# A change to a kernel

A Trainium2 kernel in raw Bass. Each change is traced through the code before it is run; then its result is given, and at the end why.

## The inputs

From the reference program:

~~~python
D_MODEL = 1024
BATCH = 1
SEQ = 512
DEPTH = 1
HG_HEADS = 8
HG_DK = 128
HG_DV = D_MODEL // HG_HEADS
HG_KWIDTH = HG_HEADS * HG_DK
HG_VWIDTH = HG_HEADS * HG_DV
HG_CHUNK = 64
AT_Q_HEADS = 16
AT_KV_HEADS = 4
AT_HEAD_DIM = D_MODEL // AT_Q_HEADS
AT_GROUP = AT_Q_HEADS // AT_KV_HEADS
WINDOW = 128
AT_BLOCK = WINDOW
AT_QWIDTH = AT_Q_HEADS * AT_HEAD_DIM
AT_KVWIDTH = AT_KV_HEADS * AT_HEAD_DIM
N_EXPERTS = 32
TOP_K = 4
D_FF_EXPERT = D_MODEL
SWIGLU_LIMIT = 7.0
SWIGLU_ALPHA = 1.702
MOE_BLOCK = 128
NORM_EPS = 1e-5
IN_SIZES = (HG_KWIDTH, HG_KWIDTH, HG_KWIDTH, HG_VWIDTH, HG_VWIDTH, AT_QWIDTH, AT_KVWIDTH, AT_KVWIDTH, D_MODEL, D_MODEL)
IN_WIDTH = sum(IN_SIZES)
IN_SPLITS = tuple(int(c) for c in np.cumsum(IN_SIZES)[:-1])
kernel_name = 'hybrid_hgrn2_swa_moe_encoder_block'
_drawn_inputs = setup_inputs
def setup_inputs(seed: int = 0) -> dict:
    key = jax.random.key(seed)
    ks = jax.random.split(key, 16)
    f32 = jnp.float32
    def nrm(k, shape, scale):
        return scale * jax.random.normal(k, shape, f32)
    x = jax.random.normal(ks[0], (BATCH, SEQ, D_MODEL), f32)
    norm_mix_gain = 1.0 + nrm(ks[1], (DEPTH, D_MODEL), 0.01)
    w_in = nrm(ks[2], (DEPTH, D_MODEL, IN_WIDTH), D_MODEL ** -0.5)
    hg_lb_fwd = nrm(ks[3], (DEPTH + 1, HG_KWIDTH), 0.1)
    hg_lb_bwd = nrm(ks[4], (DEPTH + 1, HG_KWIDTH), 0.1)
    hg_norm_gain = 1.0 + nrm(ks[5], (DEPTH, HG_DV), 0.01)
    attn_sink = nrm(ks[6], (DEPTH, AT_Q_HEADS), 0.5)
    w_out = nrm(ks[7], (DEPTH, D_MODEL, D_MODEL), D_MODEL ** -0.5)
    norm_ffn_gain = 1.0 + nrm(ks[8], (DEPTH, D_MODEL), 0.01)
    w_router = nrm(ks[9], (DEPTH, D_MODEL, N_EXPERTS), D_MODEL ** -0.5)
    b_router = nrm(ks[10], (DEPTH, N_EXPERTS), 0.01)
    w_up_gate = nrm(ks[11], (DEPTH, N_EXPERTS, D_MODEL, 2 * D_FF_EXPERT), D_MODEL ** -0.5)
    b_up_gate = nrm(ks[12], (DEPTH, N_EXPERTS, 2 * D_FF_EXPERT), 0.01)
    w_down = nrm(ks[13], (DEPTH, N_EXPERTS, D_FF_EXPERT, D_MODEL), D_FF_EXPERT ** -0.5)
    b_down = nrm(ks[14], (DEPTH, N_EXPERTS, D_MODEL), 0.01)
    final_norm_gain = 1.0 + nrm(ks[15], (D_MODEL,), 0.01)
    return {'x': x, 'norm_mix_gain': norm_mix_gain, 'w_in': w_in, 'hg_lb_fwd': hg_lb_fwd,
            'hg_lb_bwd': hg_lb_bwd, 'hg_norm_gain': hg_norm_gain, 'attn_sink': attn_sink,
            'w_out': w_out, 'norm_ffn_gain': norm_ffn_gain, 'w_router': w_router,
            'b_router': b_router, 'w_up_gate': w_up_gate, 'b_up_gate': b_up_gate,
            'w_down': w_down, 'b_down': b_down, 'final_norm_gain': final_norm_gain}
def setup_inputs(seed=0):
    import zlib
    import numpy as np
    out = dict(_drawn_inputs(seed))
    spreads = {}
    factors = {'hg_lb_fwd': 3.345,
     'hg_lb_bwd': 3.364,
     'hg_norm_gain': 2.938,
     'b_up_gate': 8.0,
     'b_down': 8.0,
     'final_norm_gain': 5.719}
    for name, (base, spread) in spreads.items():
        noise = np.random.default_rng([zlib.crc32(name.encode()), seed]).standard_normal(out[name].shape)
        drawn = base * np.exp(spread * noise) if base else spread * noise
        out[name] = __import__('jax').numpy.asarray(drawn.astype(out[name].dtype))
    for name, factor in factors.items():
        out[name] = (out[name] * factor).astype(out[name].dtype)
    return out
~~~

## The kernel

This version passes the check below. Parts that the changes do not touch are left out, as marked.

~~~python
from contextlib import ExitStack
import numpy as np
import concourse.bass as bass
from concourse import mybir
F32, F32R, BF16 = mybir.dt.float32, mybir.dt.float32r, mybir.dt.bfloat16
I32, U32 = mybir.dt.int32, mybir.dt.uint32
ALU, ACT, AX = mybir.AluOpType, mybir.ActivationFunctionType, mybir.AxisListType
P = 128
T, D = 512, 1024
NT, KD = T // P, D // P
NH = 8
CH = 64
NCH = T // CH
QH, KVH, DH = 16, 4, 64
# ... lines 15 to 43 left out
    same = (i[None] // CH) == (s // CH)
# ... lines 45 to 63 left out
def build(nc, x, norm_mix_gain, w_in, hg_lb_fwd, hg_lb_bwd, hg_norm_gain, attn_sink, w_out,
# ... lines 65 to 69 left out
    yd = nc.dram_tensor("yd", [TOPK * T, D], F32, kind="Internal").ap()
    BASE = 16512
    at = [BASE]
    def sb(name, shape, dt=F32):
        size = int(np.prod(shape[1:])) * (2 if dt == BF16 else 4)
        t = nc.alloc_sbuf_tensor_at(name, shape, dt, offset=at[0])
        at[0] += -(-size // 32) * 32
        return t
# ... lines 78 to 87 left out
    xnH = sb("xnH", [P, KD, T], F32R)
    xnL = sb("xnL", [P, KD, T], F32R)
# ... lines 90 to 97 left out
    thF = sb("thF", [P, T]); thB = sb("thB", [P, T])
    qp = sb("qp", [P, T])
    fF = sb("fF", [P, T]); fB = sb("fB", [P, T])
    kF = sb("kF", [P, T]); kB = sb("kB", [P, T])
    qdF = sb("qdF", [P, T]); qdB = sb("qdB", [P, T])
    kiF = sb("kiF", [P, T]); kiB = sb("kiB", [P, T])
    dcF = sb("dcF", [P, NCH]); dcB = sb("dcB", [P, NCH])
    ktF = sb("ktF", [P, NT, P]); ktB = sb("ktB", [P, NT, P])
# ... lines 106 to 112 stand in the diff
    kdup = sb("kdup", [P, KVH, T])
    kcur = sb("kcur", [P, T])
    av = sb("av", [P, NT, KVH * DH])
    vcur = sb("vcur", [P, NT, DH])
    sbuf_s = sb("sbuf_s", [P, 2, 3 * P])
    sbuf_p = sb("sbuf_p", [P, 2, 3 * P])
    pTs = sb("pTs", [P, 2, 3, P])
# ... lines 120 to 127 left out
    at[0] = front_work
    xt = sb("xt", [P, NT, D])
    junk = sb("junk", [P, D])
    at[0] = small_top
# ... lines 132 to 135 left out
    at[0] = max(moe_w_top, front_w_top)
    at[0] = max(at[0], front_work)
# ... lines 138 to 153 left out
    at[0] = mid_top - 3 * D * 4
    ovf = sb("ovf", [P, 4, NE * (NB - 1)])
    at[0] = moe_work
    rT = sb("rT", [P, KD, T])
    at[0] = mid_top
# ... lines 159 to 180 left out
    at[0] = moe_work + 8192
# ... lines 182 to 184 left out
    at[0] = moe_work
# ... lines 186 to 192 left out
    at[0] = small_top + 4 * 2 * FF * 4
    braw = sb("braw", [3 * NE, 3 * D])
    assert at[0] <= small_top + RAW * 2 * FF * 4
    at[0] = small_top
# ... lines 197 to 199 left out
    nc_psum = nc.alloc_psum_tensor("psum", [P, 8 * 512], F32)
    bank = [nc_psum[:, i * 512:(i + 1) * 512] for i in range(8)]
    def sem(name):
        return nc.alloc_semaphore(name)
    def sems(name, n):
        return [sem(f"{name}{i}") for i in range(n)]
    ident = cst[:, K_ID:K_TF]
    eps = cst[:, K_EPS:K_EPS + 1]
    gain_mix = [vecs[:, R_NG + k:R_NG + k + 1] for k in range(KD)]
    def mm3(ps, lh, ll, rh, rl, start, stop):
        nc.tensor.matmul(ps, lh, rh, start=start, stop=False)
        nc.tensor.matmul(ps, lh, rl, start=False, stop=False)
        return nc.tensor.matmul(ps, ll, rh, start=False, stop=stop)
    id_in, eps_in, cst_in, vec_in, bc_in = sem("id_in"), sem("eps_in"), sem("cst_in"), sem("vec_in"), sem("bc_in")
    x_in = sems("x_in", NT)
    fraw_in, wraw_in = sems("fraw_in", 4), sems("wraw_in", RAW)
    kdup_in = sem("kdup_in")
    sq0, sd0, rs0, xn0 = sem("sq0"), sem("sd0"), sem("rs0"), sem("xn0")
    xt_done, xh_done, xl_done = sem("xt_done"), sem("xh_done"), sem("xl_done")
    vecT_done, vec_ready, lb_step, lb_exp = sem("vecT_done"), sem("vec_ready"), sem("lb_step"), sem("lb_exp")
    zeroed = sem("zeroed")
    w_hi, w_lo, proj_done = sem("w_hi"), sem("w_lo"), sem("proj_done")
    kd_ready, av_ready = sem("kd_ready"), sem("av_ready")
    th_ready, f_ready, k_ready, ln_ready, cum_ready = sem("th_ready"), sem("f_ready"), sem("k_ready"), sem("ln_ready"), sem("cum_ready")
# ... lines 224 to 234 stand in the diff
    sq1, sd1, rs1, xr_ready, x2_out = sem("sq1"), sem("sd1"), sem("rs1"), sem("xr_ready"), sems("x2_out", 2)
    b_in, b_step = sem("b_in"), sem("b_step")
    mi_ready, rT_done, rT_ready, wr_in, lg_done, r_step, rexp_ready = sem("mi_ready"), sem("rT_done"), sem("rT_ready"), sem("wr_in"), sem("lg_done"), sem("r_step"), sem("rexp_ready")
    tri_ready, mask_ready, pos_done, place_ready = sem("tri_ready"), sem("mask_ready"), sem("pos_done"), sem("place_ready")
    hot_slot_ready, hot_col_ready, hot_col_p_ready, tabT_done, tab_ready = sem("hot_slot_ready"), sem("hot_col_ready"), sem("hot_col_p_ready"), sem("tabT_done"), sem("tab_ready")
    over_ready, over_out = sem("over_ready"), sem("over_out")
    p_hi, p_lo, p_used = sem("p_hi"), sem("p_lo"), sem("p_used")
    sel_ready = sems("sel_ready", 2)
    ix_ready, xg_in, xg_zero = sem("ix_ready"), sem("xg_in"), sem("xg_zero")
    xT_done, xTh_ready, xTl_ready = sem("xT_done"), sem("xTh_ready"), sem("xTl_ready")
    ucl_ready, sg_ready, act_ready = sem("ucl_ready"), sem("sg_ready"), sem("act_ready")
    aT_done, aTh_ready, aTl_ready = sem("aT_done"), sem("aTh_ready"), sem("aTl_ready")
    y_ready, y_out, experts_done = sem("y_ready"), sem("y_out"), sem("experts_done")
    yk_in, yk_edge, acc_step, sq2, sd2, rs2, fs_ready, fin_p_ready, fin_ready, out_done = sems("yk_in", NT - 2), sems("yk_edge", 2 * TOPK), sem("acc_step"), sem("sq2"), sem("sd2"), sem("rs2"), sem("fs_ready"), sem("fin_p_ready"), sem("fin_ready"), sems("out_done", 2)
    nsink_ready, ixs_ready = sem("nsink_ready"), sem("ixs_ready")
# ... lines 250 to 255 stand in the diff
    block_cols = [C_AQ, C_FF, C_FB, C_Q, C_V, C_G, C_GA, C_GB]
    w_in_t = w_in.rearrange("(k p) n -> p k n", p=P)
    def at_head(fn, eng):
        fn(0, True, False)
        with eng.Fori(1, NH - 1) as h:
            fn(h, False, False)
        fn(NH - 1, False, True)
    POOL_HOT = tuple(range(NT * TOPK - 3, NT * TOPK))
    def first(i):
        return isinstance(i, int) and i == 0
    def wait_split(eng, k, b):
        eng.wait_ge(p_lo, BODY * k + (b + 1))
    def high(act, k, b):
        act.wait_ge(wraw_in[b % RAW], 16 * BODY // RAW * k + 16 * (b // RAW + 1))
        if not (first(k) and b < SPLIT):
            act.wait_ge(p_used, BODY * k + (b + 1 - SPLIT))
        nc.scalar.activation(wH[:, b % SPLIT, :], wraw[:, b % RAW, :], ACT.Copy).then_inc(p_hi, 1)
    def up_at(i, over=False):
        return (i, 4) if over or first(i) else (i, 0)
# ... lines 275 to 293 left out
    with nc.Block() as block:
        @block.sync
        def _(sp):
# ... lines 297 to 304 left out
            def load_block(slot, col, free):
                src = w_in_t[:, :, bass.ds(col, P)] if not isinstance(col, int) else w_in_t[:, :, col:col + P]
# ... lines 307 to 309 left out
                sp.dma_start(fraw[:, slot, :, :], src).then_inc(fraw_in[slot], 16)
            for b, col in enumerate((C_AK, C_AK + P, C_AV, C_AV + P)):
                load_block(b, col, None)
            sp.dma_start(gainq[:, :], hg_norm_gain.to_broadcast([P, P])).then_inc(bc_in, 16)
            sp.dma_start(sinkb[:, :], attn_sink.to_broadcast([P, QH])).then_inc(bc_in, 16)
# ... lines 315 to 321 left out
            sp.wait_ge(w_lo, PRE_B + 8 * NH)
            sp.wait_ge(proj_done, PRE_G + 8 * NH)
            d_src0 = w_out.rearrange("(q k p) n -> q p k n", p=P, k=2)
            def load_piece(k, b, src):
# ... lines 326 to 329 left out
                sp.dma_start(wraw[:, b % RAW, :] if len(src.shape) == 2 else
                             wraw[:, b % RAW, :].rearrange("p (k n) -> p k n", k=2), src).then_inc(wraw_in[b % RAW], 16)
# ... lines 332 to 340 left out
            sp.wait_ge(mg_ready, NH)
            for j in range(NT):
                sp.dma_start(hres[:, j, :], x[0, j * P:(j + 1) * P, :]).then_inc(h_in, 16)
            sp.dma_start(ngain[:, :], norm_ffn_gain.to_broadcast([P, D])).then_inc(gains_in, 16)
            sp.dma_start(wr[:, :, :], w_router[0].rearrange("(k p) n -> p k n", p=P)).then_inc(wr_in, 16)
            sp.dma_start(brb[:, :], b_router.to_broadcast([P, NE])).then_inc(wr_in, 16)
            sp.dma_start(fgain[:, :], final_norm_gain.rearrange("(a n) -> a n", a=1).to_broadcast([P, D])).then_inc(gains_in, 16)
# ... lines 348 to 392 left out
        def _(pe):
# ... lines 394 to 397 left out
            for k in range(KD):
                for j in range(NT):
                    if k == 0:
                        pe.wait_ge(xn0, j + 1)
                    last = nc.tensor.transpose(bank[k][:, j * P:(j + 1) * P], xt[:, j, k * P:(k + 1) * P], ident)
# ... lines 403 to 413 left out
            def project_tokens(g, j, nblk, ready, bank_sem, bank_n):
                pe.wait_ge(w_lo, ready)
                pe.wait_ge(bank_sem, bank_n)
                ps = bank[g % 2][:, 0:nblk * P].rearrange("p (b n) -> p b n", b=nblk)
                tok = slice(j * P, (j + 1) * P)
                for k in range(KD):
                    last = mm3(ps, xnH[:, k, tok], xnL[:, k, tok], tsH[:, k, 0:nblk, :], tsL[:, k, 0:nblk, :],
                               k == 0, k == KD - 1)
                last.then_inc(proj_done, 1)
            project_cols(0, 0, True, 1, None, None)
            project_cols(1, 1, False, 2, None, None)
            for j, (s_, n_) in enumerate(((kd_ready, 2), (kd_ready, 4), (av_ready, 1), (av_ready, 2))):
                project_tokens(2 + j, j, 2, 4, s_, n_)
# ... lines 427 to 452 stand in the diff
                        for qd, S, has in ((qdF, SF, n > 0), (qdB, SB, n < NCH - 1)):
                            if has:
                                last = nc.tensor.matmul(half, qd[:, tok], S[:, n, :], start=False, stop=True,
                                                        skip_group_check=True)
                last.then_inc(o_done, 1)
            def scores(h, us):
                if us[0] == 0:
                    pe.wait_ge(aq_ready, h + 1)
                    pe.wait_ge(kcur_ready, h + 1)
                for u in us:
                    n, a = UNITS[u]
                    if u >= 2:
                        pe.wait_ge(s_ready, 8 * h + (u - 1))
                    elif not first(h):
                        pe.wait_ge(st_ready, 14 * (h - 1) + 1)
                    tiles, c0 = span(n)
                    half = slice(a * DH, (a + 1) * DH)
                    nc.tensor.matmul(bank[4 + a][:, 0:len(tiles) * P], aqT[half, n * P:(n + 1) * P],
                                     kcur[half, tiles[0] * P:(tiles[-1] + 1) * P], start=True, stop=True).then_inc(s_done, 1)
            def turn(h, us):
                for u in us:
                    n, a = UNITS[u]
                    tiles, _ = span(n)
                    pe.wait_ge(p_ready, 8 * h + u + 1)
                    if u >= 2:
                        pe.wait_ge(pT_ready, 8 * h + (u - 1))
                    elif not first(h):
                        pe.wait_ge(kt_ready, 2 * h)
                        pe.wait_ge(sc_ready, 2 * h)
                    for i in range(len(tiles)):
# ... lines 483 to 500 stand in the diff
                if d == 0:
                    pe.wait_ge(pT_ready, 8 * h + 8)
                else:
                    pe.wait_ge(kt_ready, 2 * h + 1)
                for j in range(NT):
                    last = nc.tensor.transpose(bank[2][:, j * P:(j + 1) * P], ki[:, j * P:(j + 1) * P], ident)
# ... lines 507 to 515 stand in the diff
                if is_first:
                    project_cols(0, 0, False, pb + 1, av_ready, 3)
                else:
                    project_cols(0, 0, False, pb + 1, ts_free, 4 * h - 1)
                    updates(h - 1)
                project_cols(1, 1, False, pb + 2, av_ready if is_first else ts_free, 4 if is_first else 4 * h)
                scores(h, (0, 1))
                project_cols(2, 0, False, pb + 3, aq_ready, h + 1)
                if not is_first:
# ... lines 525 to 533 left out
                turn(h, (4, 5))
                scores(h, (6, 7))
                project_tokens(5, 1, 4, pb + 8, q_ready, h + 1)
                attend(h, (4, 5))
                turn(h, (6, 7))
                project_tokens(6, 2, 4, pb + 8, ts_free, 4 * h + 1)
# ... lines 540 to 545 stand in the diff
            output(NH - 1)
            def half_piece(kk, n):
                return slice(kk * D + n * 512, kk * D + (n + 1) * 512)
            for k in range(KD):
                b_ = 2 + k % 6
                if k >= 6:
                    pe.wait_ge(ml_done, k - 5)
                elif k == 0:
                    pe.wait_ge(mg_ready, NH)
                for j in range(NT):
                    last = nc.tensor.transpose(bank[b_][:, j * P:(j + 1) * P], merged[:, j, k * P:(k + 1) * P], ident)
# ... lines 557 to 572 left out
            def turn_rows(j):
                pe.wait_ge(xr_ready, j + 1)
                for half in range(2):
                    if j:
                        pe.wait_ge(rT_ready, 2 * (j - 1) + half + 1)
                    for k in range(4 * half, 4 * half + 4):
                        last = nc.tensor.transpose(bank[half][:, (k % 4) * P:(k % 4 + 1) * P], xr[:, j % 2, k * P:(k + 1) * P], ident)
# ... lines 580 to 604 left out
            for t in range(NT):
                nc.tensor.matmul(bank[6][:, (t + 1) * NE:(NT + 1) * NE], tri[:, 1, :],
                                 msk[:, t:t + 1, :].to_broadcast([P, NT - t, NE]), start=False, stop=False,
                                 skip_group_check=True)
# ... lines 609 to 691 left out
        def _(act):
            A = nc.scalar.activation
            act.wait_ge(lb_step, 2)
            A(lbs[:, 2:4, :], lbs[:, 0:2, :], ACT.Exp).then_inc(lb_exp, 1)
            for j in range(NT):
# ... lines 697 to 699 left out
                A(junk[:, :], xt[:, j, :], ACT.Square, accum_out=stat[:, j:j + 1]).then_inc(sq0, 1)
            for j in range(NT):
# ... lines 702 to 704 left out
                A(stat[:, 8 + j:9 + j], stat[:, j:j + 1], ACT.Sqrt, scale=1.0 / D, bias=eps).then_inc(sd0, 1)
            def split_ws(b, slot, raw_slot, raw_n, used):
# ... lines 707 to 709 left out
                A(wsH[:, slot, :, :], fraw[:, raw_slot, :, :], ACT.Copy).then_inc(w_hi, 1)
            def split_ts(b, col, raw_slot, raw_n, used):
# ... lines 712 to 714 left out
                A(tsH[:, :, col, :], fraw[:, raw_slot, :, :], ACT.Copy).then_inc(w_hi, 1)
            split_ws(0, 0, 0, 16, None)
            split_ws(1, 1, 1, 16, None)
            for k in range(KD):
                act.wait_ge(xt_done, k + 1)
                A(xnH[:, k, :], bank[k], ACT.Copy, scale=gain_mix[k]).then_inc(xh_done, 1)
# ... lines 721 to 728 left out
            def exps(h, us):
                for u in us:
                    tiles, _ = span(UNITS[u][0])
                    w = len(tiles) * P
# ... lines 733 to 735 left out
                    elif not first(h):
                        act.wait_ge(pT_done, 8 * h)
                    a = UNITS[u][1]
                    A(sbuf_p[:, a, 0:w], sbuf_s[:, a, 0:w], ACT.Exp, bias=att[:, 8 + u:9 + u], scale=SCALE,
                      accum_out=att[:, 16 + u:17 + u]).then_inc(p_ready, 1)
            def evac_pT(h, us):
                for u in us:
                    tiles, _ = span(UNITS[u][0])
# ... lines 744 to 752 stand in the diff
                act.wait_ge(proj_done, 8 * h + (PRE_G + 4 + j + 1))
                if j == 0 and not first(h):
                    act.wait_ge(att_step, 2 * h)
                A(tht[:, j, :, :], bank[j % 2][:, P:4 * P].rearrange("p (b n) -> p b n", b=3), ACT.Tanh,
                  scale=0.5).then_inc(tht_ready, 1)
            def table_ahead(func, n):
                A(stat[:, 48 + n:49 + n], eps, func)
            def norm_square(h):
                act.wait_ge(o_done, h + 1)
                A(ogt[:, :, :], bank[6].rearrange("p (j v) -> p j v", j=NT), ACT.Square).then_inc(osq_ready, 1)
            def norm_sqrt(h):
                act.wait_ge(oms_ready, h + 1)
                A(orow[:, 4:8], orow[:, 8:12], ACT.Sqrt, scale=1.0 / P, bias=eps).then_inc(osd_ready, 1)
            def exp_cum(h, d):
                cum, qd, ki = ((thF, qdF, kiF), (thB, qdB, kiB))[d]
                act.wait_ge(cum_ready, 2 * h + d + 1)
                A(qd[:, :], cum[:, :], ACT.Exp).then_inc(ec_ready, 1)
                A(ki[:, :], cum[:, :], ACT.Exp, scale=-1.0).then_inc(ec_ready, 1)
            def evac_kT(h, d):
                act.wait_ge(kT_done, 2 * h + d + 1)
# ... lines 773 to 783 stand in the diff
                    split(h, 0)
                    split(h, 1)
                act.wait_ge(proj_done, pg + 1)
                if not is_first:
                    act.wait_ge(s_done, 8 * h)
                A(aqT[:, :], bank[0], ACT.Copy).then_inc(aq_ready, 1)
                split(h, 2)
                act.wait_ge(proj_done, pg + 2)
                if not is_first:
                    act.wait_ge(ec_ready, 4 * h)
                A(thF[:, :], bank[1], ACT.Tanh, scale=0.5).then_inc(th_ready, 1)
# ... lines 795 to 799 left out
                A(thB[:, :], bank[0], ACT.Tanh, scale=0.5).then_inc(th_ready, 1)
                split(h, 6)
                split(h, 7)
                if not is_first:
# ... lines 804 to 806 left out
                if not is_first:
                    norm_sqrt(h - 1)
                act.wait_ge(proj_done, pg + 4)
                if not is_first:
                    act.wait_ge(qk_ready, 4 * h)
                A(qp[:, :], bank[1], ACT.Tanh, scale=0.5).then_inc(th_ready, 1)
# ... lines 813 to 816 left out
                A(fF[:, :], fF[:, :], ACT.Ln).then_inc(ln_ready, 1)
                A(fB[:, :], fB[:, :], ACT.Ln).then_inc(ln_ready, 1)
                token_gates(h, 0)
                if not is_last:
# ... lines 821 to 823 left out
                if not is_first:
                    act.wait_ge(o_done, h)
# ... lines 826 to 828 left out
                if not is_last:
                    split(h + 1, 1)
                evac_pT(h, (6, 7))
                exp_cum(h, 1)
                act.wait_ge(nm_ready, 8 * h + 8)
# ... lines 834 to 844 stand in the diff
            norm_square(NH - 1)
            norm_sqrt(NH - 1)
            for k in range(KD):
                act.wait_ge(mT_done, k + 1)
                A(mTH[:, k, :], bank[2 + k % 6], ACT.Copy).then_inc(mh_done, 1)
            high(act, 0, 3)
            def second_norm(j):
# ... lines 852 to 855 left out
                A(xr[:, j % 2, :], hres[:, j, :], ACT.Square, accum_out=stat[:, 16 + j:17 + j]).then_inc(sq1, 1)
                act.wait_ge(sq1, j + 1)
                A(stat[:, 24 + j:25 + j], stat[:, 16 + j:17 + j], ACT.Sqrt, scale=1.0 / D, bias=eps).then_inc(sd1, 1)
            def rows_turned(j):
                for half in range(2):
                    act.wait_ge(rT_done, 2 * j + half + 1)
                    A(rT[:, 4 * half:4 * half + 4, j * P:(j + 1) * P],
                      bank[half].rearrange("p (k t) -> p k t", k=4), ACT.Copy).then_inc(rT_ready, 1)
# ... lines 864 to 874 left out
            for j in range(NT):
                A(gst[:, j, 0:4], v8[:, j, 0:4], ACT.Exp, bias=gst[:, j, 4:5], accum_out=gst[:, j, 5:6]).then_inc(rexp_ready, 1)
            def x_high(i, last_up):
                for b_ in range(2):
# ... lines 879 to 881 left out
                    A(xTH[:, 4 * b_:4 * b_ + 4, :], bank[6 + b_][:, 0:4 * BLK].rearrange("p (k s) -> p k s", k=4), ACT.Copy).then_inc(xTh_ready, 1)
# ... lines 883 to 889 left out
            def silu(i, over=False):
# ... lines 891 to 893 left out
                A(sg[0:BLK, :], hu[0:BLK, 0:FF], ACT.Silu, scale=ALPHA).then_inc(sg_ready, 1)
            def y_evac(i, over=False):
# ... lines 896 to 898 left out
                A(ysb[0:BLK, :], ybank[0:BLK, :], ACT.Copy).then_inc(y_ready, 1)
# ... lines 900 to 946 left out
            for j in range(NT):
# ... lines 948 to 950 left out
                A(fin[:, j % 2, :], acc[:, j % 2, :], ACT.Square, accum_out=stat[:, 32 + j:33 + j]).then_inc(sq2, 1)
                act.wait_ge(sq2, j + 1)
                A(stat[:, 40 + j:41 + j], stat[:, 32 + j:33 + j], ACT.Sqrt, scale=1.0 / D, bias=eps).then_inc(sd2, 1)
                if j < NT - 1:
                    act.wait_ge(rs2, j + 1)
                    A(fin[:, j % 2, :], acc[:, j % 2, :], ACT.Copy, scale=stat[:, 44 + j:45 + j]).then_inc(fs_ready, 1)
        @block.vector
        def _(dve):
# ... lines 959 to 974 left out
            V.tensor_tensor(lbs[:, 5, :], lbs[:, 2, :], lbs[:, 3, :], ALU.add).then_inc(lb_step, 1)
# ... lines 976 to 980 left out
            for t, (m, a) in ((fa, (-0.5, 0.5)), (fb_, (0.5, 0.5)), (fn, (0.25, -0.25)), (fk, (-0.25, 0.25))):
                V.tensor_scalar(t[:, :], lbs[:, 7, :], m, a, ALU.mult, ALU.add).then_inc(lb_step, 1)
# ... lines 983 to 1002 left out
            for kt_ in range(2):
                dve.wait_ge(proj_done, kt_ + 1)
                V.tensor_copy(kdup[0:DH, 2 * kt_, :], bank[kt_][0:DH, :]).then_inc(kd_ready, 1)
                V.tensor_copy(kdup[DH:P, 2 * kt_ + 1, :], bank[kt_][DH:P, :]).then_inc(kd_ready, 1)
            split(0, 1)
            for j in range(NT):
                dve.wait_ge(proj_done, 2 + j + 1)
                V.tensor_scalar(av[:, j, :], bank[j % 2][:, 0:KVH * DH], 0.5, None, ALU.mult).then_inc(av_ready, 1)
            def states(h, d):
                U, S, dc = ((nc_psum[:, 4 * 512:6 * 512], SF, dcF), (nc_psum[:, 6 * 512:8 * 512], SB, dcB))[d]
                U = U.rearrange("p (n v) -> p n v", n=NCH)
                n0 = 14 * h + 7 * d
                dve.wait_ge(U_done, 2 * h + d + 1)
                if not first(h):
                    dve.wait_ge(o_done, h)
                src, dst = ((0, 7), (1, 8)) if d == 0 else ((1, 8), (0, 7))
                V.tensor_tensor(S[:, dst[0]:dst[1], :], U[:, src[0]:src[1], :],
                                dc[:, src[0]:src[1]].unsqueeze(2).to_broadcast([P, 7, P]), ALU.mult).then_inc(st_ready, 1)
                for s in range(6):
                    n, b = (2 + s, 1 + s) if d == 0 else (5 - s, 6 - s)
                    dve.wait_ge(st_ready, n0 + (s + 1))
                    V.scalar_tensor_tensor(out=S[:, n, :], in0=S[:, b, :], scalar=dc[:, b:b + 1], in1=S[:, n, :],
                                           op0=ALU.mult, op1=ALU.add).then_inc(st_ready, 1)
            def softmax_front(h, us):
                for u in us:
                    n, a = UNITS[u]
                    tiles, c0 = span(n)
                    w = len(tiles) * P
                    dve.wait_ge(s_done, 8 * h + u + 1)
                    if u >= 2:
                        dve.wait_ge(p_ready, 8 * h + (u - 1))
                    elif not first(h):
                        dve.wait_ge(p_ready, 8 * h)
                    V.scalar_tensor_tensor(out=sbuf_s[:, a, 0:w], in0=cst[:, K_REL + c0:K_REL + c0 + w],
                                           scalar=cst[:, bass.ds(2 * h + (K_SL + a), 1)], in1=bank[4 + a][:, 0:w],
                                           op0=ALU.mult, op1=ALU.add).then_inc(s_ready, 1)
                for u in us:
                    n, a = UNITS[u]
                    w = len(span(n)[0]) * P
                    dve.wait_ge(s_ready, 8 * h + u + 1)
                    V.tensor_reduce(att[:, u:u + 1], sbuf_s[:, a, 0:w], AX.X, ALU.max).then_inc(mx_ready, 1)
                for u in us:
                    a = UNITS[u][1]
                    dve.wait_ge(mx_ready, 8 * h + u + 1)
                    if u == 0 and not first(h):
# ... lines 1048 to 1050 left out
            def gate(h, d):
                th, f, k = ((thF, fF, kF), (thB, fB, kB))[d]
                dve.wait_ge(th_ready, 3 * h + d + 1)
                if d == 0 and not first(h):
                    dve.wait_ge(qk_ready, 4 * h)
                col = bass.ds(h + 8 * d, 1)
                V.tensor_scalar(f[:, :], th[:, :], fa[:, col], fb_[:, col], ALU.mult, ALU.add).then_inc(f_ready, 1)
                V.tensor_scalar(k[:, :], th[:, :], fn[:, col], fk[:, col], ALU.mult, ALU.add).then_inc(k_ready, 1)
            def cumulate(h, d):
# ... lines 1060 to 1064 left out
                V.tensor_tensor_scan(th[:, ::step], cst[:, K_KF:K_KB] if d == 0 else cst[:, K_KB:K_REL][:, ::-1],
                                     f[:, ::step], 0.0, ALU.mult, ALU.add).then_inc(cum_ready, 1)
            def chunk_decay(h, d):
                qd, dc, c = ((qdF, dcF, CH - 1), (qdB, dcB, 0))[d]
                dve.wait_ge(ec_ready, 4 * h + 2 * d + 2)
                V.tensor_copy(dc[:, :], qd[:, :].rearrange("p (n c) -> p n c", c=CH)[:, :, c]).then_inc(dc_ready, 1)
            def token_tile(h, j):
                dve.wait_ge(tht_ready, 4 * h + j + 1)
                if j == 0 and not first(h):
                    dve.wait_ge(mg_ready, h)
                    dve.wait_ge(U_done, 2 * h)
                V.tensor_copy(vv[:, j, :], bank[j % 2][:, 0:P]).then_inc(v_ready, 1)
                V.scalar_tensor_tensor(out=G1[:, j, :], in0=tht[:, j, 0, :], scalar=1.0, in1=bank[j % 2][:, P:2 * P],
                                       op0=ALU.add, op1=ALU.mult).then_inc(ts_free, 1)
                dve.wait_ge(ts_free, 4 * h + j + 1)
                V.scalar_tensor_tensor(out=G1[:, j, :], in0=tht[:, j, 1, :], scalar=1.0, in1=G1[:, j, :],
# ... lines 1081 to 1087 stand in the diff
            def norm_stats(h):
                dve.wait_ge(osq_ready, h + 1)
                V.tensor_reduce(orow[:, 8:12], ogt[:, :, :], AX.X, ALU.add).then_inc(oms_ready, 1)
            def gated_output(h):
                dve.wait_ge(osd_ready, h + 1)
                V.reciprocal(orow[:, 12:16], orow[:, 4:8]).then_inc(ors_ready, 1)
                dve.wait_ge(ors_ready, h + 1)
                dve.wait_ge(G1_ready, 4 * h + 4)
                for j in range(NT):
                    V.scalar_tensor_tensor(out=ogt[:, j, :], in0=bank[6][:, j * P:(j + 1) * P], scalar=orow[:, 12 + j:13 + j],
                                           in1=G1[:, j, :], op0=ALU.mult, op1=ALU.mult).then_inc(og_ready, 1)
                dve.wait_ge(og_ready, 4 * h + 4)
                dve.wait_ge(ma_ready, h + 1)
                m = merged[:, :, bass.ds(h * P, P)]
                V.tensor_tensor(m, m, ogt[:, :, :], ALU.add).then_inc(mg_ready, 1)
            def sink_sum(h, part):
                if part == 0:
                    dve.wait_ge(nm_ready, 8 * h + 8)
                    V.tensor_tensor(att[:, 24:32].rearrange("p (n a) -> p n a", a=2),
                                    att[:, 8:16].rearrange("p (n a) -> p n a", a=2),
                                    sinkb[:, bass.ds(2 * h, 2)].unsqueeze(1).to_broadcast([P, NT, 2]), ALU.add).then_inc(l_step, 1)
                else:
                    dve.wait_ge(se_ready, h + 1)
                    dve.wait_ge(p_ready, 8 * h + 8)
                    V.tensor_tensor(att[:, 40:48], att[:, 32:40], att[:, 16:24], ALU.add).then_inc(l_step, 1)
                    dve.wait_ge(l_step, 3 * h + 2)
# ... lines 1114 to 1122 stand in the diff
                V.scalar_tensor_tensor(out=attn1[:, :, :], in0=tht[:, :, 2, :], scalar=1.0, in1=attn1[:, :, :],
                                       op0=ALU.add, op1=ALU.mult).then_inc(att_step, 1)
                dve.wait_ge(att_step, 2 * h + 2)
                V.tensor_copy(merged[:, :, bass.ds(h * P, P)], attn1[:, :, :]).then_inc(ma_ready, 1)
            def head(h, is_first, is_last):
                split(h, 2)
                if not is_first:
# ... lines 1130 to 1136 left out
                if not is_first:
# ... lines 1138 to 1142 left out
                if not is_first:
                    gated_output(h - 1)
                dve.wait_ge(th_ready, 3 * h + 3)
                V.scalar_tensor_tensor(out=qp[:, :], in0=qp[:, :], scalar=1.0, in1=bank[1], op0=ALU.add,
# ... lines 1147 to 1151 left out
                if not is_last:
# ... lines 1153 to 1189 left out
            def second_norm(j):
# ... lines 1191 to 1194 left out
                for n in range(2):
                    hs = hres[:, j, n * 512:(n + 1) * 512]
                    V.tensor_tensor(hs, hs, bank[2 * j + n], ALU.add).then_inc(h_ready, 1)
# ... lines 1198 to 1223 left out
            with nc.allow_low_precision(reason="a sum of zeros and at most one one"):
                V.tensor_reduce(msk[:, 0:NT, :], oh[:, :, :, :].rearrange("p j k e -> p j e k"), AX.X, ALU.add).then_inc(mask_ready, 1)
# ... lines 1226 to 1233 left out
            V.scalar_tensor_tensor(out=colf[:, :].rearrange("p (j k) -> p j k", j=NT), in0=idf[:, :, 0:TOPK], scalar=float(NBC),
                                   in1=blk_[:, :].rearrange("p (j k) -> p j k", j=NT), op0=ALU.mult,
                                   op1=ALU.add).then_inc(place_ready, 1)
# ... lines 1237 to 1252 left out
            V.tensor_scalar(tab[:, :, 0], tab[:, :, 1], NONE | (T - 1), None, ALU.bitwise_and).then_inc(tab_ready, 1)
# ... lines 1254 to 1353 left out
            def gather_sum(j):
# ... lines 1355 to 1358 left out
                for k in range(TOPK):
# ... lines 1360 to 1363 left out
                    V.scalar_tensor_tensor(out=acc[:, j % 2, :], in0=yk[:, j, k, :], scalar=gates[:, j, k:k + 1],
                                           in1=acc[:, j % 2, :] if k else hres[:, j, :], op0=ALU.mult, op1=ALU.add).then_inc(acc_step, 1)
# ... lines 1366 to 1376 left out
                if j:
                    final_norm(j - 1)
            final_norm(NT - 1)
        @block.gpsimd
        def _(gp):
# ... lines 1382 to 1388 stand in the diff
                src, dst = (slice(0, DH), slice(DH, P)) if kv % 2 == 0 else (slice(DH, P), slice(0, DH))
                gp.wait_ge(kd_ready, 2 * (kv // 2) + 2)
                gp.dma_start(kdup[dst, kv, :], kdup[src, kv, :]).then_inc(kdup_in, 16)
            gp.wait_ge(kdup_in, 16 * KVH)
            gp.wait_ge(av_ready, NT)
            def decayed(h, d):
                qd, ki, k = ((qdF, kiF, kF), (qdB, kiB, kB))[d]
# ... lines 1396 to 1399 left out
                G.tensor_tensor(qd[:, :], qp[:, :], qd[:, :], ALU.mult).then_inc(qk_ready, 1)
                G.tensor_tensor(ki[:, :], k[:, :], ki[:, :], ALU.mult).then_inc(qk_ready, 1)
            def kv_of(h):
                kv = h // 2
                if not first(h):
                    gp.wait_ge(s_done, 8 * h)
# ... lines 1406 to 1412 stand in the diff
                decayed(h, 1)
# ... lines 1414 to 1433 stand in the diff
            gp.wait_ge(mg_ready, NH)
            G.memset(msk[:, NT, :], 0.0).then_inc(tri_ready, 1)
            G.tensor_copy(tri[:, :, :], cst[:, K_LT:K_CD].rearrange("p (a s) -> p a s", a=2)).then_inc(tri_ready, 1)
            gp.wait_ge(b_in, 16 * 6)
            step = [0]
# ... lines 1439 to 1442 left out
            chain(G.tensor_scalar(braw[:, FF:2 * FF], braw[:, FF:2 * FF], 1.0, None, ALU.add))
            chain(G.tensor_copy(bias[:, :], braw[:, :]))
            for left in (2 * NE, NE):
                chain(G.tensor_tensor(braw[0:left, :], braw[0:left, :], bias[0:left, :], ALU.subtract))
                chain(G.tensor_copy(bias[0:left, :], braw[0:left, :]))
            assert step[0] == BIAS_STEPS
            gp.wait_ge(lg_done, NT)
            G.memset(xg[:, :], 0.0).then_inc(xg_zero, 1)
            gp.wait_ge(p_used, 4)
            gp.wait_ge(place_ready, 1)
            for n in POOL_HOT:
                G.tensor_scalar(hot_col[:, n, :], cst[:, K_IO:K_LT], colf[:, n:n + 1], cst[:, K_AS + n:K_AS + n + 1],
# ... lines 1455 to 1459 left out
            last_token, last_assignment = gp.to_reg(T - 1), gp.to_reg(TOPK * T - 1)
            def gather(i, code):
                if not first(i):
                    gp.wait_ge(xT_done, 2 * i)
                src = tab[:, code, :] if isinstance(code, int) else tab[:, bass.ds(code, 1), :].rearrange("p o c -> p (o c)")
                G.tensor_copy(ixg[:, :], src).then_inc(ix_ready, 1)
# ... lines 1466 to 1470 left out
            def scatter(i, code):
                src = tab[:, code, :] if isinstance(code, int) else tab[:, bass.ds(code, 1), :].rearrange("p o c -> p (o c)")
# ... lines 1473 to 1477 left out
                G.tensor_copy(ixs[:, :], src).then_inc(ixs_ready, 1)
# ... lines 1479 to 1497 left out
            G.memset(done[:, :], 0.0).then_inc(experts_done, 1)
            gp.wait_ge(gains_in, 32)
            for j in range(NT - 1):
                gp.wait_ge(fs_ready, j + 1)
                G.tensor_tensor(fin[:, j % 2, :], fin[:, j % 2, :], fgain[:, :], ALU.mult).then_inc(fin_p_ready, 1)
# ... lines 1503 to 1516 left out
~~~

## The check

Each version is built for the chip and then run in the instruction-level simulator with its race detector on. The run must end, and the outputs must be finite and agree with the reference within bounds. A version can fail by a data race, a semaphore race, a deadlock, NaN or inf, wrong values, a read of memory that it has not written, or a refusal by the build. The simulator fills memory that was never written with NaN and refuses most reads of bytes that still belong to an earlier tile.

## Change 1, to the kernel above

~~~diff
--- before.py
+++ after.py
@@ -106,7 +106,7 @@
     scF = sb("scF", [P, NT, P]); scB = sb("scB", [P, NT, P])
     SF = sb("SF", [P, NCH, P]); SB = sb("SB", [P, NCH, P])
     vv = sb("vv", [P, NT, P])
-    vab = sb("vab", [P, NT, 2, P])
+    oT = sb("oT", [P, T])
     tht = sb("tht", [P, NT, 3, P])
     G1 = sb("G1", [P, NT, P])
     aqT = sb("aqT", [P, T])
@@ -224,11 +224,12 @@
     q_ready, ec_ready, dc_ready, qk_ready = sem("q_ready"), sem("ec_ready"), sem("dc_ready"), sem("qk_ready")
     kT_done, kt_ready, sc_done, sc_ready = sem("kT_done"), sem("kt_ready"), sem("sc_done"), sem("sc_ready")
     U_done, st_ready, o_done = sem("U_done"), sem("st_ready"), sem("o_done")
-    tht_ready, v_ready, ts_free, G1_step, G1_ready, vab_ready = sem("tht_ready"), sem("v_ready"), sem("ts_free"), sem("G1_step"), sem("G1_ready"), sem("vab_ready")
+    tht_ready, v_ready, ts_free, G1_step, G1_ready, ss_ready = sem("tht_ready"), sem("v_ready"), sem("ts_free"), sem("G1_step"), sem("G1_ready"), sem("ss_ready")
     osq_ready, oms_ready, osd_ready, ors_ready, og_ready, mg_ready = sem("osq_ready"), sem("oms_ready"), sem("osd_ready"), sem("ors_ready"), sem("og_ready"), sem("mg_ready")
     aq_ready, kcur_ready, vcur_ready = sem("aq_ready"), sem("kcur_ready"), sem("vcur_ready")
     s_done, s_ready, mx_ready, nm_ready, p_ready = sem("s_done"), sem("s_ready"), sem("mx_ready"), sem("nm_ready"), sem("p_ready")
     pT_done, pT_ready, att_done = sem("pT_done"), sem("pT_ready"), sem("att_done")
+    oT_ready, oT_done = sem("oT_ready"), sem("oT_done")
     se_ready, l_step, att_step, ma_ready = sem("se_ready"), sem("l_step"), sem("att_step"), sem("ma_ready")
     mT_done, mh_done, ml_done = sem("mT_done"), sem("mh_done"), sem("ml_done")
     wo_done, h_in, h_ready = sem("wo_done"), sem("h_in"), sem("h_ready")
@@ -250,6 +251,7 @@
     gains_in = sem("gains_in")
     PRE_B, PRE_G = 4, 6
     UNITS = [(n, a) for n in range(NT) for a in range(2)]
+    CHUNK_PAIRS = (0, 5, 2, 7, 4, 1, 6, 3)
     def span(n):
         tiles = [t for t in (n - 1, n, n + 1) if 0 <= t < NT]
         return tiles, (tiles[0] - (n - 1)) * P
@@ -427,26 +429,24 @@
             U4 = nc_psum[:, 4 * 512:6 * 512].rearrange("p (n v) -> p n v", n=NCH)
             U6 = nc_psum[:, 6 * 512:8 * 512].rearrange("p (n v) -> p n v", n=NCH)
             def updates(h):
-                pe.wait_ge(vab_ready, 2 * h + 2)
+                pe.wait_ge(v_ready, 4 * h + 4)
                 for d, (kt, U) in enumerate(((ktF, U4), (ktB, U6))):
                     pe.wait_ge(kt_ready, 2 * h + d + 1)
                     if d == 0:
-                        pe.wait_ge(s_ready, 8 * h + 8)
-                    else:
                         pe.wait_ge(att_step, 2 * h + 1)
-                        if not first(h):
-                            pe.wait_ge(og_ready, 4 * h)
-                    for j in range(NT):
-                        last = nc.tensor.matmul(U[:, 2 * j:2 * j + 2, :], kt[:, j, :], vab[:, j, :, :],
+                    elif not first(h):
+                        pe.wait_ge(og_ready, 4 * h)
+                    for n in CHUNK_PAIRS:
+                        rows_of = slice(n % 2 * CH, (n % 2 + 1) * CH)
+                        last = nc.tensor.matmul(U[:, n, :], kt[rows_of, n // 2, :], vv[rows_of, n // 2, :],
                                                 start=True, stop=True)
                     last.then_inc(U_done, 1)
             def output(h):
                 pe.wait_ge(st_ready, 14 * h + 14)
-                pe.wait_ge(sc_ready, 2 * h + 2)
+                pe.wait_ge(ss_ready, h + 1)
                 for j in range(NT):
                     ps = bank[6][:, j * P:(j + 1) * P]
                     nc.tensor.matmul(ps, scF[:, j, :], vv[:, j, :], start=True, stop=False, skip_group_check=True)
-                    nc.tensor.matmul(ps, scB[:, j, :], vv[:, j, :], start=False, stop=False, skip_group_check=True)
                     for c in range(2):
                         n = 2 * j + c
                         tok, half = slice(n * CH, (n + 1) * CH), bank[6][c * CH:(c + 1) * CH, j * P:(j + 1) * P]
@@ -483,18 +483,24 @@
                         last = nc.tensor.transpose(bank[2 + a][:, i * P:(i + 1) * P], sbuf_p[:, a, i * P:(i + 1) * P], ident)
                     last.then_inc(pT_done, 1)
             def attend(h, us):
-                for u in us:
-                    n, a = UNITS[u]
-                    tiles, _ = span(n)
-                    pe.wait_ge(pT_ready, 8 * h + u + 1)
-                    if u == 0:
-                        pe.wait_ge(vcur_ready, h + 1)
-                        if not first(h):
-                            pe.wait_ge(st_ready, 14 * h)
-                    for i, t in enumerate(tiles):
-                        last = nc.tensor.matmul(bank[7][:, n * P + a * DH:n * P + (a + 1) * DH], pTs[:, a, i, :],
-                                                vcur[:, t, :], start=i == 0, stop=i == len(tiles) - 1)
-                    last.then_inc(att_done, 1)
+                n = UNITS[us[0]][0]
+                tiles, _ = span(n)
+                pe.wait_ge(pT_ready, 8 * h + us[1] + 1)
+                if us[0] == 0:
+                    pe.wait_ge(vcur_ready, h + 1)
+                    if not first(h):
+                        pe.wait_ge(st_ready, 14 * h)
+                for i, t in enumerate(tiles):
+                    for a in range(2):
+                        last = nc.tensor.matmul(bank[7][a * DH:(a + 1) * DH, n * P:(n + 1) * P], vcur[:, t, :],
+                                                pTs[:, a, i, :], start=i == 0, stop=i == len(tiles) - 1)
+                last.then_inc(att_done, 1)
+            def turn_attention(h):
+                pe.wait_ge(oT_ready, h + 1)
+                pe.wait_ge(s_ready, 8 * h + 8)
+                for j in range(NT):
+                    last = nc.tensor.transpose(bank[4][:, j * P:(j + 1) * P], oT[:, j * P:(j + 1) * P], ident)
+                last.then_inc(oT_done, 1)
             def keys_and_chunk_scores(h, d):
                 ki, qd = ((kiF, qdF), (kiB, qdB))[d]
                 pe.wait_ge(qk_ready, 4 * h + 2 * d + 2)
@@ -507,9 +513,10 @@
                 last.then_inc(kT_done, 1)
                 if d == 1:
                     pe.wait_ge(sc_ready, 2 * h + 1)
-                for j in range(NT):
-                    tok = slice(j * P, (j + 1) * P)
-                    last = nc.tensor.matmul(bank[3][:, tok], ki[:, tok], qd[:, tok], start=True, stop=True)
+                for n in range(NCH):
+                    tok = slice(n * CH, (n + 1) * CH)
+                    last = nc.tensor.matmul(bank[3][n % 2 * CH:(n % 2 + 1) * CH, tok], ki[:, tok], qd[:, tok],
+                                            start=True, stop=True, skip_group_check=True)
                 last.then_inc(sc_done, 1)
             def head(h, is_first, is_last):
                 pg, pb = 8 * h + PRE_G, 8 * h + PRE_B
@@ -540,6 +547,7 @@
                 attend(h, (6, 7))
                 keys_and_chunk_scores(h, 0)
                 project_tokens(7, 3, 4, pb + 8, ts_free, 4 * h + 2)
+                turn_attention(h)
                 keys_and_chunk_scores(h, 1)
             at_head(head, pe)
             updates(NH - 1)
@@ -744,9 +752,9 @@
                     a = UNITS[u][1]
                     act.wait_ge(pT_done, 8 * h + u + 1)
                     if u >= 2:
-                        act.wait_ge(att_done, 8 * h + (u - 1))
+                        act.wait_ge(att_done, 4 * h + u // 2)
                     elif not first(h):
-                        act.wait_ge(att_done, 8 * h)
+                        act.wait_ge(att_done, 4 * h)
                     A(pTs[:, a, 0:len(tiles), :], bank[2 + a][:, 0:len(tiles) * P].rearrange("p (i s) -> p i s", s=P),
                       ACT.Copy).then_inc(pT_ready, 1)
             def token_gates(h, j):
@@ -773,11 +781,11 @@
                 if d == 0 and not first(h):
                     act.wait_ge(U_done, 2 * h)
                 A((ktF, ktB)[d][:, :, :], bank[2].rearrange("p (j s) -> p j s", j=NT), ACT.Copy).then_inc(kt_ready, 1)
-            def values_by_chunk(h):
-                act.wait_ge(v_ready, 4 * h + 4)
-                act.wait_ge(U_done, 2 * h)
-                A(vab[0:CH, :, 0, :], vv[0:CH, :, :], ACT.Copy).then_inc(vab_ready, 1)
-                A(vab[CH:P, :, 1, :], vv[CH:P, :, :], ACT.Copy).then_inc(vab_ready, 1)
+            def evac_oT(h):
+                act.wait_ge(att_done, 4 * h + 4)
+                if not first(h):
+                    act.wait_ge(oT_done, h)
+                A(oT[:, :], bank[7], ACT.Copy).then_inc(oT_ready, 1)
             def head(h, is_first, is_last):
                 pg = 8 * h + PRE_G
                 if is_first:
@@ -834,11 +842,11 @@
                 act.wait_ge(l_step, 3 * h + 1)
                 A(att[:, 32:40], att[:, 24:32], ACT.Exp).then_inc(se_ready, 1)
                 token_gates(h, 2)
+                evac_oT(h)
                 evac_kT(h, 0)
                 token_gates(h, 3)
                 evac_kT(h, 1)
             at_head(head, act)
-            values_by_chunk(NH - 1)
             for q in range(3):
                 high(act, 0, q)
             table_ahead(ACT.Sqrt, 0)
@@ -1081,7 +1089,7 @@
                                        op0=ALU.add, op1=ALU.mult).then_inc(G1_step, 1)
             def mask_scores(h, d):
                 sc, m = ((scF, K_TF), (scB, K_TB))[d]
-                dve.wait_ge(zeroed, 3)
+                dve.wait_ge(zeroed, 2)
                 dve.wait_ge(sc_done, 2 * h + d + 1)
                 V.copy_predicated(sc[:, :, :], cst[:, m:m + P].bitcast(I32).unsqueeze(1).to_broadcast([P, NT, P]),
                                   bank[3].rearrange("p (j c) -> p j c", j=NT)).then_inc(sc_ready, 1)
@@ -1114,9 +1122,9 @@
                     V.reciprocal(att[:, 48:56], att[:, 40:48]).then_inc(l_step, 1)
             def gated_attention(h):
                 dve.wait_ge(l_step, 3 * h + 3)
-                dve.wait_ge(att_done, 8 * h + 8)
+                dve.wait_ge(oT_done, h + 1)
                 V.tensor_tensor(attn1[:, :, :].rearrange("p j (a d) -> p (j a) d", a=2),
-                                bank[7].rearrange("p (g d) -> p g d", d=DH),
+                                bank[4].rearrange("p (g d) -> p g d", d=DH),
                                 att[:, 48:56].unsqueeze(2).to_broadcast([P, 8, DH]), ALU.mult).then_inc(att_step, 1)
                 dve.wait_ge(att_step, 2 * h + 1)
                 dve.wait_ge(tht_ready, 4 * h + 4)
@@ -1382,7 +1390,6 @@
             G = nc.gpsimd
             G.memset(scF[:, :, :], 0.0).then_inc(zeroed, 1)
             G.memset(scB[:, :, :], 0.0).then_inc(zeroed, 1)
-            G.memset(vab[:, :, :, :], 0.0).then_inc(zeroed, 1)
             gp.wait_ge(bc_in, 32)
             G.tensor_scalar(nsink[:, :], sinkb[:, :], -1.0, None, ALU.mult).then_inc(nsink_ready, 1)
             for kv in range(KVH):
@@ -1406,7 +1413,7 @@
                 src = kdup[:, kv, :] if isinstance(h, int) else kdup[:, bass.ds(kv, 1), :].rearrange("p o t -> p (o t)")
                 G.tensor_copy(kcur[:, :], src).then_inc(kcur_ready, 1)
                 if not first(h):
-                    gp.wait_ge(att_done, 8 * h)
+                    gp.wait_ge(att_done, 4 * h)
                 G.tensor_copy(vcur[:, :, :], av[:, :, bass.ds(kv * DH, DH)]).then_inc(vcur_ready, 1)
             def head(h, is_first, is_last):
                 decayed(h, 0)
@@ -1414,20 +1421,11 @@
                 for j in range(NT):
                     gp.wait_ge(G1_step, 4 * h + j + 1)
                     G.tensor_tensor(G1[:, j, :], G1[:, j, :], gainq[:, :], ALU.mult).then_inc(G1_ready, 1)
-                if is_last:
-                    return
-                gp.wait_ge(zeroed, 3)
-                gp.wait_ge(v_ready, 4 * h + 4)
-                if not is_first:
-                    gp.wait_ge(U_done, 2 * h)
-                gp.wait_ge(G1_ready, 4 * h + 4)
-                G.tensor_copy(vab[0:CH, :, 0, :], vv[0:CH, :, :]).then_inc(vab_ready, 1)
-                gp.wait_ge(zeroed, 3)
-                gp.wait_ge(vab_ready, 2 * h + 1)
-                G.tensor_copy(vab[CH:P, :, 1, :], vv[CH:P, :, :]).then_inc(vab_ready, 1)
-                gp.wait_ge(vab_ready, 2 * h + 2)
-                kv_of(h + 1)
-            gp.wait_ge(zeroed, 3)
+                if not is_last:
+                    kv_of(h + 1)
+                gp.wait_ge(sc_ready, 2 * h + 2)
+                G.tensor_tensor(scF[:, :, :], scF[:, :, :], scB[:, :, :], ALU.add).then_inc(ss_ready, 1)
+            gp.wait_ge(zeroed, 2)
             gp.wait_ge(lb_step, 10)
             kv_of(0)
             at_head(head, gp)
~~~

### Trace

1. The hunks in order:
- SBUF: `vab` [P,NT,2,P] (4096 B per partition) goes, `oT` [P,T] (2048 B) arrives.
- Semaphores: `vab_ready` goes; `ss_ready`, `oT_ready`, `oT_done` arrive. `CHUNK_PAIRS` is new.
- PE `updates`: 64-row operands from `kt` and `vv` into banks 4 to 7, with new waits.
- PE `output`: waits `ss_ready`; the `scB` matmul goes.
- PE `attend`: writes transposed output into bank 7, one `att_done` per pair.
- PE `turn_attention`: `oT` into bank 4.
- PE chunk scores: eight 64x64 blocks into bank 3.
- ACT: `att_done` counts halved; `values_by_chunk` becomes `evac_oT`.
- DVE: `zeroed` 2; `gated_attention` reads bank 4 after `oT_done`.
- Pool: the `vab` memset and copies go; `scF = scF + scB` with `ss_ready`.

2. Space. The region shrinks by 2048 B, so no limit is approached. Name check: the printed diff replaces every printed use of `vab`.

3. `attend` values. The new call has stationary `vcur[:, t, :]` (K=128 keys, M=64) and moving `pTs[:, a, i, :]` (128 keys by 128 queries), so the output is d by query at partitions `a * DH`, columns `n * P`. For n=0 the tiles are (0,1), giving i=0,1; for n=1 i=0,1,2; for n=3 i=0,1. Do the two interleaved groups clear each other's bits? Group a=0 writes quadrants 0-1 and a=1 writes quadrants 2-3. The Trainium skill's PSUM page states that the zero region is bank x written quadrants and that groups in different quadrants are independent. The sums stand.

4. `att_done` counts. Head h gives 4h+1 to 4h+4. `evac_pT` u=2,3 waits 4h+1; u=4,5 waits 4h+2; u=6,7 waits 4h+3; u=0,1 waits 4h. Each is the attend that last read that `pTs[:, a]`. `attend` waits `pT_ready` 8h+us[1]+1, covering both units. Pool's `vcur` write in `kv_of` waits 4h. All agree.

5. `oT` path. ACT waits `att_done` 4h+4 and copies all of bank 7 (four n, both halves written). PE waits `oT_ready` h+1 and `s_ready` 8h+8, then transposes each 128-column block into bank 4: query on partitions, columns j*128 + a*64 + d. `gated_attention` views this as `(g d)` with g = 2j+a, matching `att[:, 48:56]`. Reuse of `oT` waits `oT_done` h. The next PE write of bank 4 is `updates(h)`, which waits `att_step` 2h+1, after the DVE read. Bank 7 is overwritten by `updates` d=1, after PE has passed `oT_ready`. Bank 5's score readers finished at `s_ready` 8h+8. Ordered.

6. Does this chain close a cycle? PE's `turn_attention` needs ACT's `evac_oT`, which precedes `token_gates(h, 3)` on ACT. `gated_attention` already needs `tht_ready` 4h+4, that same later point. Before it, ACT needs `att_done`, from `attend(h, (6, 7))`, earlier on PE. PE does not wait for `att_step` 2h+1 until the following `updates(h)`. The exact DVE place of `gated_attention` is left out, but what `turn_attention` waits for is earlier than the `tht_ready` 4h+4 already needed there. No cycle appears.

7. `updates`. `kt[rows_of, n // 2, :]` and `vv[rows_of, n // 2, :]` both start at partition 0 or 64, K=64; output `U[:, n, :]` is chunk n's kt.T @ vv, equal to the old product with zero padding. `vv` is complete at `v_ready` 4h+4. The next `vv` write waits `mg_ready` h and `U_done` 2h. Banks for d=0 in `CHUNK_PAIRS`: 4,5,4,5,5,4,5,4. Neighbouring entries 7 and 4 are different row tiles in one bank (5). The Trainium skill says software must keep different row tiles off one bank at the same time, since these can collide. Chunk 4 shares its row tile with chunk 2, so it queues behind that, while chunk 7 may be finishing: a possible overlap on the chip. Whether the simulator models it cannot be read from the code; it stays a possibility.

8. Chunk scores. Chunk n writes bank 3 partitions n%2*64 on, columns 64n to 64n+63. The off-diagonal 64x64 blocks are not written here, yet `copy_predicated` reads the full bank. Are those bytes unwritten? The opening loop transposes into `bank[k][:, j*P:(j+1)*P]` for every k including 3, so they hold finite data. The mask source has the term `same = (i[None] // CH) == (s // CH)`, though its use is left out; the old output also needed a same-chunk mask, since cross-chunk terms come from the states. This closes. The PE column tiles touch disjoint quadrants.

9. The sum. Old: `scF` and `scB` were zeroed once by Pool and each head overwrote only its masked elements, so the others stayed zero for ever. New: `G.tensor_tensor(scF[:, :, :], scF[:, :, :], scB[:, :, :], ALU.add)` writes back into `scF`. Does anything restore zeros between heads? Take in-chunk element e inside the backward mask and outside the forward mask.
- Head 0: `scF[e]` = 0 from the memset; `scB[e]` = b0; after the add `scF[e]` = b0. Correct.
- Head 1: `mask_scores(1, 0)` is `copy_predicated` with `K_TF`; e is outside it, so b0 remains. `scB[e]` = b1; after the add, b0+b1. The right value is b1.
- Head 4: b0+b1+b2+b3+b4. Head 7: the sum of all eight.
The printed `mask_scores` writes nothing else, and `G.memset(scF...)` stands outside `head`. If the two masks were equal, e would not exist, but separate constants `K_TF` and `K_TB` serve a forward and a backward scan, so they are the opposite triangles. The suspicion does not close.

10. Size and ordering of that fault. `output` multiplies `scF` by `vv` for head 1 onward, so another head's backward scores weight this head's values. The per-head norm leaves an order-one error in `merged`, which reaches `w_out` and the router. The values stay finite.

11. Races around the sum. Pool waits `sc_ready` 2h+2, after both DVE copies. PE `output` waits `ss_ready` h+1. The next DVE write of `scF` waits `sc_done` 2(h+1)+1, from PE matmuls; the call of `output(h)` inside `head` is left out, but PE must issue it before the next head's scores for the old code's ordering too. `zeroed` now reaches exactly 2, and both waits say 2. Pool's `sc_ready` wait in head h needs scores whose inputs `decayed(h, 0)` and `decayed(h, 1)` already made.

12. Forecast. The certain fault is the stale backward part accumulating in `scF` from head 1 on, on every schedule. The row-tile neighbours 7 and 4 in one bank are only a possible collision and rank below. The run should end with finite but wrong outputs.

Verdict before the run: it gives wrong values (chance of passing: 4 in 100).

### Result

The version failed with a data race.

~~~text
PsumBankConflict: PSUM bank conflict (core 0): PE WRITE(psum) and the earlier PE WRITE(psum) both use PSUM bank 5, partitions 0-31, and nothing orders them: the earlier instruction is PE instruction #473 and engine PE is only synchronized with PE instructions through #433. PSUM collision: two Tensor Engine matmuls from different row tiles (stationary operands at SBUF partitions 64 and 0, tiling mode 64x128) write the same PSUM bank quadrant (partitions 0-127 and 0-127) without ordering. The PE array runs different row tiles of one tiling mode concurrently; on trn2 this is NRT error 1004 (PSUM_COLLISION) at 4 or more fp32 columns per matmul and silently wrong sums at 1-2 columns.
Prior Instruction I-1226 :  PE Matmult out=[dt.float32@psum_set+2944:[[4096, 128], [1, 128]]] in=[dt.float32@vv_85_set+33152:[[512, 64], [1, 128]], dt.float32@ktF_79_set+33152:[[512, 64], [1, 128]]] start_tensor_calc=True stop_tensor_calc=True tile_size=(64, 128) tile_position=(64, 0) 
Current Instruction I-1227 :  PE Matmult out=[dt.float32@psum_set+2560:[[4096, 128], [1, 128]]] in=[dt.float32@vv_85_set+256:[[512, 64], [1, 128]], dt.float32@ktF_79_set+256:[[512, 64], [1, 128]]] start_tensor_calc=True stop_tensor_calc=True tile_size=(64, 128) tile_position=(0, 0) 
~~~

## Trying a fix

Step 7 found it: prior I-1226 is chunk 7 (rows 64), current I-1227 chunk 4 (rows 0), both in bank 5. PE needs its own completion wait between the halves of `CHUNK_PAIRS`, for both `U4` and `U6`. Step 9's accumulating `scF` needs a separate sum tile.

~~~diff
--- before.py
+++ after.py
@@ -107,4 +107,5 @@
     SF = sb("SF", [P, NCH, P]); SB = sb("SB", [P, NCH, P])
     vv = sb("vv", [P, NT, P])
+    scS = sb("scS", [P, NT, P])
     oT = sb("oT", [P, T])
     tht = sb("tht", [P, NT, 3, P])
@@ -437,5 +438,8 @@
                     elif not first(h):
                         pe.wait_ge(og_ready, 4 * h)
-                    for n in CHUNK_PAIRS:
+                    for i, n in enumerate(CHUNK_PAIRS):
+                        if i == NCH // 2:
+                            last.then_inc(oT_done, 1)
+                            pe.wait_ge(oT_done, 3 * h + d + 2)
                         rows_of = slice(n % 2 * CH, (n % 2 + 1) * CH)
                         last = nc.tensor.matmul(U[:, n, :], kt[rows_of, n // 2, :], vv[rows_of, n // 2, :],
@@ -447,5 +451,5 @@
                 for j in range(NT):
                     ps = bank[6][:, j * P:(j + 1) * P]
-                    nc.tensor.matmul(ps, scF[:, j, :], vv[:, j, :], start=True, stop=False, skip_group_check=True)
+                    nc.tensor.matmul(ps, scS[:, j, :], vv[:, j, :], start=True, stop=False, skip_group_check=True)
                     for c in range(2):
                         n = 2 * j + c
@@ -785,5 +789,5 @@
                 act.wait_ge(att_done, 4 * h + 4)
                 if not first(h):
-                    act.wait_ge(oT_done, h)
+                    act.wait_ge(oT_done, 3 * h - 2)
                 A(oT[:, :], bank[7], ACT.Copy).then_inc(oT_ready, 1)
             def head(h, is_first, is_last):
@@ -1123,5 +1127,5 @@
             def gated_attention(h):
                 dve.wait_ge(l_step, 3 * h + 3)
-                dve.wait_ge(oT_done, h + 1)
+                dve.wait_ge(oT_done, 3 * h + 1)
                 V.tensor_tensor(attn1[:, :, :].rearrange("p j (a d) -> p (j a) d", a=2),
                                 bank[4].rearrange("p (g d) -> p g d", d=DH),
@@ -1425,5 +1429,7 @@
                     kv_of(h + 1)
                 gp.wait_ge(sc_ready, 2 * h + 2)
-                G.tensor_tensor(scF[:, :, :], scF[:, :, :], scB[:, :, :], ALU.add).then_inc(ss_ready, 1)
+                if not is_first:
+                    gp.wait_ge(o_done, h)
+                G.tensor_tensor(scS[:, :, :], scF[:, :, :], scB[:, :, :], ALU.add).then_inc(ss_ready, 1)
             gp.wait_ge(zeroed, 2)
             gp.wait_ge(lb_step, 10)
~~~

Each half gives a bank one row tile, and PE waits between halves. Per head `oT_done` counts the transpose, then both half marks: 3h+1, 3h+2, 3h+3. No semaphore is added, and later increments follow the counted ones. `scS` keeps the zeros of `scF` and `scB`, and its 2048 B restore the old space total. Its `o_done` wait needs only the previous sum. The remaining risk is left-out call order and later heads, which never ran. Chance of passing: 86 in 100.

The patched version passed the check.

The pass confirms that the split halves and the separate `scS` agree with the reference; the patched version was not run on a chip. The patch cures both faults, but no run tested the `scS` hunk alone. It gives up the 2048 B saved. "Its `o_done` wait needs only the previous sum" is false: `output` also waits `st_ready`. The forecast names left-out call order as a risk.

## Why change 1 failed

The PSUM page of the Trainium skill gives the rule: two TensorE writes from different row tiles of one tiling mode must not meet unordered in one bank × quadrant. The earlier kernel used all 128 rows of `kt` and the zero-padded `vab`, so these lines had no row tiles to collide.

The second fault has its own rule: a tile that `copy_predicated` fills only under its mask must hold zeros elsewhere at each head's fill. A sum written back into it breaks this unless the zeros are restored, and nothing here restores them.

A chip would be harmed by the collision: the PSUM page measured error 1004 at four or more fp32 columns, and here there are 128.

The trace in hindsight. Step 7 found the exact pair, "Neighbouring entries 7 and 4 are different row tiles in one bank (5)", and then downgraded it: "it stays a possibility". Chunk 4 queues behind chunk 2 on their row tile, but that does not hold it behind chunk 7, and no wait stands between. That made it a definite fault; the false part was to rate it as only possible. Being neighbours is not needed either: chunks 2 and 1 in bank 4 also had different row tiles and no wait between them.

The step left open whether the simulator models this; the message shows that it does, and the result counts it as a data race.

Step 12 then ranked the value fault first and forecast that the run would end with finite but wrong outputs; the run stopped at the conflict instead. `updates(0)` comes before head 1's stale sum can matter, so the conflict is met first.

The second fault, steps 9 and 10, follows from the code, but its effect was not run alone. The patched version does not have it: it adds into a separate `scS`, which `output` reads.

To carry over. When a change splits full-row matmuls into row tiles, here of 64 rows, list for each TensorE write its row tile, its PSUM bank and its quadrants. Two writes from different row tiles of one tiling mode into one bank × quadrant, neighbours or not, are a definite fault unless a wait or an explicit drain orders the later one after the completion of the earlier.
